# A change to a kernel

A Trainium2 kernel in Tile for eight cores. Each change is traced through the code before it is run; then its result is given, and at the end why.

## The inputs

From the reference program:

~~~python
D_MODEL = 2048
BATCH = 1
SEQ = 256
DEPTH = 2
HEAD_DIM = 64
N_Q_HEADS = 16
N_KV_HEADS = 4
Q_PER_KV = N_Q_HEADS // N_KV_HEADS
ATTN_WIDTH = N_Q_HEADS * HEAD_DIM
KV_WIDTH = N_KV_HEADS * HEAD_DIM
WINDOW = 128
BLOCK = 128
ROPE_THETA = 10000.0
SGU_GROUPS = 8
SGU_GROUP_DIM = 128
SGU_WIDTH = SGU_GROUPS * SGU_GROUP_DIM
CHUNK = 128
N_BRANCHES = 2
D_FF = ((-(-8 * D_MODEL // 3) + 255) // 256) * 256
IN_WIDTH = ATTN_WIDTH + 2 * KV_WIDTH + 2 * SGU_WIDTH + N_BRANCHES * D_MODEL
EPS = 1e-6
kernel_name = "hybrid_gated_swa_sgu_block"
_drawn_inputs = setup_float32
def setup_float32(seed: int = 0) -> dict:
    key = jax.random.key(0)
    ks = jax.random.split(key, 17)
    D = D_MODEL
    def nrm(k, shape, scale):
        return jax.random.normal(k, shape, jnp.float32) * scale
    return {
        "x": nrm(ks[0], (BATCH, SEQ, D), 1.0),
        "mix_norm": 1.0 + nrm(ks[1], (DEPTH, D), 0.02),
        "w_in": nrm(ks[2], (DEPTH, D, IN_WIDTH), D ** -0.5),
        "q_norm": 1.0 + nrm(ks[3], (DEPTH, HEAD_DIM), 0.02),
        "k_norm": 1.0 + nrm(ks[4], (DEPTH, HEAD_DIM), 0.02),
        "sinks": nrm(ks[5], (DEPTH, N_Q_HEADS), 0.5),
        "sgu_ln_g": 1.0 + nrm(ks[6], (DEPTH, SGU_WIDTH), 0.02),
        "sgu_ln_b": nrm(ks[7], (DEPTH, SGU_WIDTH), 0.02),
        "w_spatial": nrm(ks[8], (DEPTH, SGU_GROUPS, CHUNK, CHUNK), 0.5 * CHUNK ** -0.5),
        "b_spatial": 1.0 + nrm(ks[9], (DEPTH, SGU_GROUPS, CHUNK), 0.02),
        "w_attn_branch": nrm(ks[10], (DEPTH, ATTN_WIDTH, D), ATTN_WIDTH ** -0.5),
        "w_sgu_branch": nrm(ks[11], (DEPTH, SGU_WIDTH, D), SGU_WIDTH ** -0.5),
        "w_out": nrm(ks[12], (DEPTH, D, D), D ** -0.5),
        "ffn_norm": 1.0 + nrm(ks[13], (DEPTH, D), 0.02),
        "w_gate": nrm(ks[14], (DEPTH, D, D_FF), D ** -0.5),
        "w_up": nrm(ks[15], (DEPTH, D, D_FF), D ** -0.5),
        "w_down": nrm(ks[16], (DEPTH, D_FF, D), D_FF ** -0.5),
    }
def setup_float32(seed=0):
    import zlib
    import numpy as np
    out = dict(_drawn_inputs(seed))
    spreads = {}
    factors = {'mix_norm': 4.044,
     'q_norm': 8.0,
     'k_norm': 8.0,
     'sinks': 197.044,
     'sgu_ln_g': 24.456,
     'sgu_ln_b': 24.146,
     'b_spatial': 5.525,
     'ffn_norm': 10.292}
    for name, (base, spread) in spreads.items():
        noise = np.random.default_rng([zlib.crc32(name.encode()), seed]).standard_normal(out[name].shape)
        drawn = base * np.exp(spread * noise) if base else spread * noise
        out[name] = __import__('jax').numpy.asarray(drawn.astype(out[name].dtype))
    for name, factor in factors.items():
        out[name] = (out[name] * factor).astype(out[name].dtype)
    return out
def setup_inputs():
    return {k: jnp.asarray(v).astype(jnp.bfloat16) for k, v in setup_float32(0).items()}
~~~

## The kernel

This version passes the check below. Parts that the changes do not touch are left out, as marked.

~~~python
import math
import re
import numpy as np
import ml_dtypes
import concourse.bass as bass
from concourse import mybir
A3 = ("core_a", "core_b", "hbm")
BF = mybir.dt.bfloat16
F32 = mybir.dt.float32
I32 = mybir.dt.int32
U16 = mybir.dt.uint16
ALU = mybir.AluOpType
AF = mybir.ActivationFunctionType
AX = mybir.AxisListType
EPS = 1e-6
ALL = [list(range(8))]
GELU_C = math.sqrt(0.044715)
GELU_K = math.sqrt(2.0 / math.pi)
FFCH = ((0, 384), (384, 320))
def input_shard_spec():
    return {
        "sgu_ln_g": (None, A3),
# ... lines 23 to 49 left out
def kernel(tc, ins, outs):
    nc = tc.nc
    out = outs[0]
    consts_d = nc.inline_tensor(_tables().view(np.uint16), name="c_tables")
    V, S, G, T = nc.vector, nc.scalar, nc.gpsimd, nc.tensor
    SYNC = mybir.DependencyInfo(mybir.DependencyClass.Sync, mybir.DependencyReason.DATA)
    with tc.sbuf_pool(name="wp", bufs=1) as wp, tc.sbuf_pool(name="cp", bufs=1) as cp, \
# ... lines 57 to 59 left out
        pid = nc.sync.partition_id()
# ... lines 61 to 63 left out
        def wload(o, i):
            d = nc.sync.dma_start(out=o, in_=i)
            shape = i.shape
            us = 2.0 * float(np.prod(shape)) / 333e3 * (2 if shape[-1] < 256 else 1)
            ahead = 0.0
            for e, t in reversed(chain):
                ahead += t
                if ahead >= pace[0]:
                    tc.add_manual_dep(d.ins, e.ins.name, SYNC, reason="pace")
                    break
            chain.append((d, us))
            return d
        mhalf = cp.tile([128, 3], F32, name="mhalf")
        G.memset(mhalf[:], -0.5)
        consts = cp.tile([128, 896], U16, name="consts")
        S.dma_start(out=consts[:, 0:128], in_=consts_d[:, 0:128])
        g0r = cp.tile([16, 128], BF, name="g0r")
        S.dma_start(out=g0r[:], in_=ins["mix_norm"][0, :].rearrange("(t p) -> t p", p=128))
        gcr = cp.tile([6, 128], BF, name="gcr")
        xt = []
        for h in range(2):
            t = xp.tile([128, 2048], BF, name=f"xt{h}")
            wload(t[:], ins["x"][0, 128 * h:128 * h + 128, :])
            xt.append(t)
        ident = consts[:, 0:128].bitcast(BF)
# ... lines 89 to 91 left out
        def bload(src, shape, name, q=G):
            n = int(np.prod(shape))
            t = cp.tile([128, n], BF, name=name)
            q.dma_start(out=t[:], in_=src.partition_broadcast(128))
            if len(shape) == 1:
                return t
            return [t[:, i * shape[1]:(i + 1) * shape[1]] for i in range(shape[0])]
        qw = bload(ins["q_norm"][:, :].flatten(), (2, 64), "qw")
        kw = bload(ins["k_norm"][:, :].flatten(), (2, 64), "kw")
        lg, lb, snk = [], [], []
        w_sp = cp.tile([128, 2, 128], BF, name="w_sp")
        bs = cp.tile([128, 2], BF, name="bs")
        def load_tables():
            nc.sync.dma_start(out=consts[:, 128:640], in_=consts_d[:, 128:640])
        def load_small():
            nc.sync.dma_start(out=consts[:, 640:896], in_=consts_d[:, 640:896])
            snk.extend(bload(ins["sinks"][:, :].flatten(), (2, 2), "snk", nc.sync))
            nc.sync.dma_start(out=w_sp[:], in_=ins["w_spatial"][:, 0].rearrange("l i j -> i l j"))
            lg.extend(bload(ins["sgu_ln_g"][:, :].flatten(), (2, 128), "lg", nc.sync))
            lb.extend(bload(ins["sgu_ln_b"][:, :].flatten(), (2, 128), "lb", nc.sync))
            nc.sync.dma_start(out=gcr[0:4, :], in_=ins["ffn_norm"][:, :].rearrange("l (t p) -> (l t) p", p=128))
            nc.sync.dma_start(out=gcr[4:6, :], in_=ins["mix_norm"][1, bass.ds(pid * 256, 256)].rearrange("(t p) -> t p", p=128))
            nc.sync.dma_start(out=bs[:], in_=ins["b_spatial"][:, 0, :].rearrange("l i -> i l"))
        wd5 = wp.tile([128, 2048], BF, name="wd_5")
        V.memset(wd5[64:128, :], 0.0)
        hTt = [sp.tile([128, 6, 128], BF, name=f"hT{h}") for h in range(2)]
        for h in range(2):
            V.memset(hTt[h][64:128, 5, :], 0.0)
        wsT = []
        W = {}
        def load_mix(l):
            wi = ins["w_in"][l].rearrange("(t p) c -> p t c", p=128)
            w1 = []
            for kh in range(2):
                t = wp.tile([128, 8, 512], BF, name=f"w1_{kh}")
                ks = slice(8 * kh, 8 * kh + 8)
                for q in range(2):
                    kq, kd = slice(8 * kh + 4 * q, 8 * kh + 4 * q + 4), slice(4 * q, 4 * q + 4)
                    wload(t[:, kd, 0:128], wi[:, kq, bass.ds(pid * 128, 128)])
                    wload(t[:, kd, 128:192], wi[:, kq, bass.ds((pid // 2) * 64 + 1024, 64)])
                    wload(t[:, kd, 192:256], wi[:, kq, bass.ds((pid // 2) * 64 + 1280, 64)])
                    wload(t[:, kd, 256:384], wi[:, kq, bass.ds(pid * 128 + 1536, 128)])
                    wload(t[:, kd, 384:512], wi[:, kq, bass.ds(pid * 128 + 2560, 128)])
                    if l == 0 and kh == 0 and q == 0:
                        load_tables()
                w1.append(t)
            if l == 0:
                load_small()
            wg = []
            for kh in range(2):
                t = wp.tile([128, 8, 512], BF, name=f"wg_{kh}")
                for q in range(4):
                    kq, kd = slice(8 * kh + 2 * q, 8 * kh + 2 * q + 2), slice(2 * q, 2 * q + 2)
                    wload(t[:, kd, 0:256], wi[:, kq, bass.ds(pid * 256 + 3584, 256)])
                    wload(t[:, kd, 256:512], wi[:, kq, bass.ds(pid * 256 + 5632, 256)])
                wg.append(t)
            wa = wp.tile([128, 8, 256], BF, name="wa")
            for q in range(3):
                ks = slice(3 * q, min(3 * q + 3, 8))
                wload(wa[:, ks], ins["w_attn_branch"][l].rearrange("(t p) c -> p t c", p=128)[:, ks])
            ws = wp.tile([128, 8, 256], BF, name="ws")
            for q in range(3):
                ks = slice(3 * q, min(3 * q + 3, 8))
                wload(ws[:, ks], ins["w_sgu_branch"][l].rearrange("(t p) c -> p t c", p=128)[:, ks])
            wo = []
            wov = ins["w_out"][l].rearrange("(t p) c -> p t c", p=128)
            for kh in range(2):
                t = wp.tile([128, 8, 256], BF, name=f"wo_{kh}")
                for q in range(3):
                    k0, k1 = 3 * q, min(3 * q + 3, 8)
                    wload(t[:, k0:k1], wov[:, 8 * kh + k0:8 * kh + k1, :])
                wo.append(t)
            W[l] = dict(w1=w1, wg=wg, wa=wa, ws=ws, wo=wo)
        def load_gu(l):
            wgt, wup = [], []
            gv = ins["w_gate"][l].rearrange("(t p) c -> p t c", p=128)
            uv = ins["w_up"][l].rearrange("(t p) c -> p t c", p=128)
            for q in range(4):
                t = wp.tile([128, 4, 704], BF, name=f"wgt_{q}")
                u = wp.tile([128, 4, 704], BF, name=f"wup_{q}")
                for z in range(4):
                    wload(t[:, z], gv[:, 4 * q + z, :])
                    wload(u[:, z], uv[:, 4 * q + z, :])
                wgt.append(t)
                wup.append(u)
            W[l].update(wgt=wgt, wup=wup)
        def load_down(l):
            wd = [wp.tile([128, 2048], BF, name=f"wd_{q}") for q in range(5)] + [wd5]
            for z in range(2):
                for q in range(6):
                    n = 128 if q < 5 else 64
                    zs = slice(1024 * z, 1024 * z + 1024)
                    wload(wd[q][0:n, zs], ins["w_down"][l, 128 * q:128 * q + n, zs])
            W[l].update(wd=wd)
        def rms(ssq, tag):
            m = sp.tile([128, 1], F32, name="m_" + tag)
            G.tensor_scalar(m[:], ssq, 1.0 / 2048.0, EPS, ALU.mult, ALU.add)
            r = sp.tile([128, 1], F32, name="r_" + tag)
            G.tensor_tensor(r[:], m[:], mhalf[:, 0:1], ALU.pow)
            return m, r
        e1s = [xp.tile([128, 2, 128], BF, name=f"e1s{h}") for h in range(2)]
        e1d = [xp.tile([128, 8, 2, 128], BF, name=f"e1d{h}") for h in range(2)]
        e2s = [xp.tile([128, 2, 128], BF, name=f"e2s{h}") for h in range(2)]
        e2d = [xp.tile([128, 8, 2, 128], BF, name=f"e2d{h}") for h in range(2)]
        e3s = [xp.tile([128, 264], BF, name=f"e3s{h}") for h in range(2)]
        e3d = [xp.tile([128, 8, 264], BF, name=f"e3d{h}") for h in range(2)]
        e4s = xt
        e4d = e1d
        e5s = [xp.tile([128, 264], BF, name=f"e5s{h}") for h in range(2)]
        e5d = [xp.tile([128, 8, 264], BF, name=f"e5d{h}") for h in range(2)]
        shared = [t[:].bitcast(U16) if t.shape[-1] == 264 else t[:] for d in (e1d, e2d, e3d, e5d) for t in d]
        with tc.collective(replica_groups=ALL, shared_outs=shared, sems=21) as cc:
            sems = list(cc.sems)
            for h in range(2):
                G.memset(e3s[h][:], 0.0)
                G.memset(e5s[h][:], 0.0)
            g0p = pt.tile([128, 16], BF, name="ptr")
            T.transpose(g0p[:], g0r[:], ident[0:16, 0:16])
            g0 = cp.tile([128, 16], F32, name="g0")
            V.tensor_copy(g0[:], g0p[:])
# ... lines 212 to 217 left out
            for h in range(2):
                for q in range(4):
                    p = pt.tile([128, 4, 128], BF, name="ptr")
# ... lines 221 to 231 left out
                ssq = sp.tile([128, 1], F32, name=f"ssq0{h}")
                S.activation(sq, xt[h][:], AF.Square, accum_out=ssq[:])
                mr0.append(rms(ssq[:], f"x{h}"))
                t = xp.tile([128, 256], F32, name=f"xown{h}")
# ... lines 236 to 238 left out
            gcol = cp.tile([128, 6], F32, name="gcol")
            tril = cp.tile([128, 128], BF, name="tril")
            bsft = cp.tile([128, 2], F32, name="bsft")
            def small_consts(l):
                if l == 0:
                    G.tensor_copy(bsft[:], bs[:])
                t = cp.tile([128, 2], F32, name=f"nsnk{l}")
                G.tensor_scalar(t[:], snk[l], -1.0, None, ALU.mult)
                nsnk.append(t)
                bsf.append(bsft[:, l:l + 1])
            def rope_tables(l):
                cl, sl = [], []
                for h in range(2):
                    ct = cp.tile([128, 3, 64], F32, name=f"ct{h}")
                    st = cp.tile([128, 3, 64], F32, name=f"st{h}")
                    for j0, n, w in ((0, 2, qw[l]), (2, 1, kw[l])):
                        bc = lambda a: a.unsqueeze(1).broadcast_to([128, n, a.shape[-1]])
                        G.tensor_tensor(ct[:, j0:j0 + n, :], bc(rope[:, h, 0:64]), bc(w), ALU.mult)
                        G.tensor_tensor(st[:, j0:j0 + n, 0:32], bc(rope[:, h, 64:96]), bc(w[:, 32:64]), ALU.mult)
                        G.tensor_tensor(st[:, j0:j0 + n, 32:64], bc(rope[:, h, 96:128]), bc(w[:, 0:32]), ALU.mult)
                    cl.append(ct)
                    sl.append(st)
                CT.append(cl)
                ST.append(sl)
            def spatial_mask(l):
                wm = sp.tile([128, 128], BF, name="wspm")
                if l == 0:
                    G.tensor_scalar(tril[:], mask_a, -1.0, None, ALU.is_ge)
                G.tensor_tensor(wm[:], w_sp[:, l, :], tril[:], ALU.mult)
                return wm
            def spatial(l, wm):
                p = pt.tile([128, 128], BF, name="ptr")
                T.transpose(p[:], wm[:], ident)
                t = cp.tile([128, 128], BF, name=f"wsT{l}")
                S.activation(t[:], p[:], AF.Copy)
                wsT.append(t)
            def exchange(dst, src, h, **kw):
                recv = sems.pop(0)
                inc = cc.remote_dma_broadcast_einops(dst, src, remote_sem=recv, **kw)
                cc.wait_inc(recv, inc, acquire=[dst])
            def norm_columns():
                p = pt.tile([128, 6], BF, name="ptr")
                T.transpose(p[:], gcr[:], ident[0:6, 0:6])
                V.tensor_copy(gcol[:], p[:])
            def x_ready(h, j0, es, ed, add):
                xg = sp.tile([128, 256], BF, name=f"xgn{h}")
                V.tensor_tensor(xg[:], x_own[h][:], add, ALU.add)
                sq = sp.tile([128, 256], BF, name="sqn")
# ... lines 287 to 289 left out
                p = pt.tile([128, 2, 128], BF, name="ptr")
                for j in range(2):
                    T.transpose(p[:, j, :], xg[:, 128 * j:128 * j + 128], ident)
                V.tensor_tensor(es[h][:, 0:256].rearrange("p (a b) -> p a b", a=2), p[:],
                                gcol[:, j0:j0 + 2].unsqueeze(2).broadcast_to([128, 2, 128]), ALU.mult)
                exchange(ed[h][:].bitcast(U16), es[h][:].bitcast(U16), h, repeat="R p f -> S p R f")
            def norm_stat(ed, h, tag):
                s = sp.tile([128, 1], F32, name="ss_" + tag)
                v = ed[h][:, :, 256:258].bitcast(F32).rearrange("p a b -> p (a b)")
                V.tensor_reduce(s[:], v, AX.X, ALU.add)
                return rms(s[:], tag)
            st = {}
            def xk(h, k):
                return e5d[h][:, k // 2, 128 * (k % 2):128 * (k % 2) + 128]
            def s1(l, h):
                w = W[l]["w1"]
                p = pb.tile([128, 512], F32, name="pbig")
                d = st[l, h] = dict(p=p)
                for k in range(16):
                    T.matmul(p[:], lhsT=xk(h, k), rhs=w[k // 8][:, k % 8, :], start=k == 0, stop=k == 15)
                    if k % 4 == 3:
                        yield
                    if k == 7:
                        m, r = mr0[h] if l == 0 else norm_stat(e5d, h, f"a{h}")
                        d["r"] = r
                        sq = d["sq"] = sp.tile([128, 3, 65], F32, name=f"sqk{h}")
                        G.tensor_scalar(sq[:, :, 64], m[:].broadcast_to([128, 3]), 64.0 * EPS, None, ALU.mult)
                        d["rc"] = sp.tile([128, 1], F32, name=f"rc{h}")
                        G.tensor_scalar(d["rc"][:], r[:], GELU_C, None, ALU.mult)
                        d["hr"] = sp.tile([128, 1], F32, name=f"hr{h}")
                        G.tensor_scalar(d["hr"][:], r[:], 0.5, None, ALU.mult)
            def mixer(l, h):
                d = st[l, h]
                p, r, sq = d["p"], d["r"], d["sq"]
                ct, sn = CT[l][h], ST[l][h]
                nb = 1 + h
                nk = 128 * nb
                S.activation(sq[:, :, 0:64], p[:, 0:192].rearrange("p (a b) -> p a b", a=3), AF.Square)
                ss = sp.tile([128, 3], F32, name=f"ssk{h}")
                V.tensor_reduce(ss[:], sq[:], AX.X, ALU.add)
                rs = sp.tile([128, 3], F32, name=f"rs{h}")
                G.tensor_tensor(rs[:, 2:3], ss[:, 2:3], mhalf[:, 0:1], ALU.pow)
                G.tensor_tensor(rs[:, 0:2], ss[:, 0:2], mhalf[:, 0:2], ALU.pow)
                rp = sp.tile([128, 2], F32, name=f"rp{h}")
                G.tensor_scalar(rp[:], rs[:, 0:2], 0.125, None, ALU.mult)
                rn = sp.tile([128, 2], F32, name=f"rn{h}")
                G.tensor_scalar(rn[:], rs[:, 0:2], -0.125, None, ALU.mult)
                pq = p[:, 0:192].rearrange("p (a b) -> p a b", a=3)
                qa = sp.tile([128, 3, 64], F32, name=f"qa{h}")
                V.tensor_tensor(qa[:], pq, ct[:], ALU.mult)
                qb = sp.tile([128, 3, 64], F32, name=f"qb{h}")
                V.tensor_tensor(qb[:, :, 0:32], pq[:, :, 32:64], sn[:, :, 0:32], ALU.mult)
                V.tensor_tensor(qb[:, :, 32:64], pq[:, :, 0:32], sn[:, :, 32:64], ALU.mult)
                yield
                V.tensor_tensor(qa[:, 2, :], qa[:, 2, :], qb[:, 2, :], ALU.add)
                qr = sp.tile([128, 3, 64], BF, name=f"qr{h}")
                V.tensor_tensor(qr[:, 0:2, :], qa[:, 0:2, :], qb[:, 0:2, :], ALU.add)
                yield
                c2 = sp.tile([128, 256], F32, name=f"c2{h}")
                S.activation(qr[:, 2, :], qa[:, 2, :], AF.Copy, scale=rs[:, 2:3])
                S.activation(c2[:], p[:, 256:512], AF.Square, scale=d["rc"][:])
                yield
                z = sp.tile([128, 256], F32, name=f"z{h}")
                S.activation(z[:], p[:, 256:512], AF.Copy, scale=r[:])
                v = sp.tile([128, 64], BF, name=f"vt{h}")
                S.activation(v[:], p[:, 192:256], AF.Copy, scale=r[:])
                d["v"] = v
                yield
                tp = pt.tile([128, 3, 128], BF, name="ptr")
                for j in range(3):
                    T.transpose(tp[0:64, j, :], qr[:, j, :], ident)
                qk = sp.tile([64, 3, 128], BF, name=f"qkT{h}")
                V.tensor_copy(qk[:], tp[0:64])
                d["qk"] = qk
                sc = pt.tile([128, 2, nk], F32, name="ptr")
                T.matmul(sc[:], lhsT=ident, rhs=(mask_a, mask_b)[h].unsqueeze(1).broadcast_to([128, 2, nk]),
                         start=True, stop=False, skip_group_check=True)
                yield
                V.scalar_tensor_tensor(c2[:], c2[:], 1.0, z[:], ALU.add, ALU.mult)
                S.activation(c2[:], c2[:], AF.Tanh, scale=GELU_K)
                yield
                for hd in range(2):
                    for b in range(nb):
                        T.matmul(sc[:, hd, 128 * b:128 * b + 128], lhsT=qk[:, hd, :],
                                 rhs=st[l, h - nb + 1 + b]["qk"][:, 2, :],
                                 start=False, stop=True, skip_group_check=True)
                mx = sp.tile([128, 2], F32, name=f"mx{h}")
                V.tensor_reduce(mx[:], sc[:], AX.X, ALU.max)
                nm = sp.tile([128, 2], F32, name=f"nm{h}")
                V.tensor_tensor(nm[:], mx[:], rn[:], ALU.mult)
                yield
                V.tensor_tensor(nm[:], nm[:], nsnk[l][:], ALU.min)
                pr = sp.tile([128, 2, nk], BF, name=f"pr{h}")
                den = sp.tile([128, 2], F32, name=f"den{h}")
                es = sp.tile([128, 2], F32, name=f"es{h}")
                for hd in range(2):
                    S.activation(pr[:, hd, :], sc[:, hd, :], AF.Exp, bias=nm[:, hd:hd + 1], scale=rp[:, hd:hd + 1],
                                 accum_out=den[:, hd:hd + 1])
                V.tensor_tensor(es[:], nm[:], nsnk[l][:], ALU.subtract)
                S.activation(es[:], es[:], AF.Exp)
                gl = sp.tile([128, 256], F32, name=f"gl{h}")
                V.scalar_tensor_tensor(gl[:, 128:256], c2[:, 128:256], 1.0, z[:, 128:256], ALU.add, ALU.mult)
                bn = sp.tile([128, 6], F32, name=f"bn{h}")
                V.bn_stats(bn[:], gl[:, 128:256])
                mv = sp.tile([128, 2], F32, name=f"mv{h}")
                V.bn_aggr(mv[:], bn[:])
                lr = sp.tile([128, 1], F32, name=f"lr{h}")
                G.tensor_scalar(lr[:], mv[:, 1:2], 4.0 * EPS, None, ALU.add)
                G.tensor_tensor(lr[:], lr[:], mhalf[:, 0:1], ALU.pow)
                vc = gl[:, 128:256]
                V.scalar_tensor_tensor(vc, gl[:, 128:256], mv[:, 0:1], lg[l], ALU.subtract, ALU.mult)
                yield
                V.tensor_tensor(den[:], den[:], es[:], ALU.add)
                V.reciprocal(den[:], den[:])
                for hd in range(2):
                    V.tensor_scalar(pr[:, hd, :], pr[:, hd, :], den[:, hd:hd + 1], None, ALU.mult)
                yield
                vn = sp.tile([128, 128], BF, name=f"vn{h}")
                V.scalar_tensor_tensor(vn[:], vc, lr[:], lb[l], ALU.mult, ALU.add)
                sps = pt.tile([128, 128], F32, name="ptr")
                T.matmul(sps[:], lhsT=wsT[l][:], rhs=vn[:], start=True, stop=True)
                V.scalar_tensor_tensor(gl[:, 0:128], c2[:, 0:128], 1.0, z[:, 0:128], ALU.add, ALU.mult)
                yield
                tp = pt.tile([128, 2, nk], BF, name="ptr")
                for hd in range(2):
                    for b in range(nb):
                        T.transpose(tp[:, hd, 128 * b:128 * b + 128], pr[:, hd, 128 * b:128 * b + 128], ident)
                pT = sp.tile([128, 2, nk], BF, name=f"pT{h}")
                V.tensor_copy(pT[:], tp[:])
                yield
                so = sp.tile([128, 128], BF, name=f"so{h}")
                V.scalar_tensor_tensor(so[:], sps[:], bsf[l], gl[:, 0:128], ALU.add, ALU.mult)
                op = pt.tile([128, 128], F32, name="ptr")
                for hd in range(2):
                    for b in range(nb):
                        T.matmul(op[64 * hd:64 * hd + 64, :], lhsT=st[l, h - nb + 1 + b]["v"][:],
                                 rhs=pT[:, hd, 128 * b:128 * b + 128], start=b == 0, stop=b == nb - 1)
                tq = pt.tile([128, 128], BF, name="ptr")
                T.transpose(tq[:], so[:], ident)
                V.tensor_copy(e1s[h][:, 0, :], op[:])
                S.activation(e1s[h][:, 1, :], tq[:], AF.Copy, scale=0.5)
                exchange(e1d[h][:], e1s[h][:], h, repeat="R p a f -> S p R a f")
            def gates(l, h):
                w = W[l]["wg"]
                p = pb.tile([128, 512], F32, name="pbig")
                for k in range(16):
                    T.matmul(p[:], lhsT=xk(h, k), rhs=w[k // 8][:, k % 8, :], start=k == 0, stop=k == 15)
                    if k % 2 == 1 and k < 15:
                        yield
                t = sp.tile([128, 512], F32, name=f"tg{h}")
                S.activation(t[:], p[:], AF.Tanh, scale=st[l, h]["hr"][:])
                st[l, h]["tg"] = t
            def s2(l, h):
                w, tg = W[l], st[l, h]["tg"]
                mg = sp.tile([128, 2, 256], BF, name=f"mg{h}")
                for j in range(2):
                    p = pt.tile([128, 256], F32, name="ptr")
# ... lines 447 to 453 left out
                tp = pt.tile([128, 2, 128], F32, name="ptr")
# ... lines 455 to 459 left out
            def s3(l, h):
                w = W[l]
                p = pt.tile([128, 256], F32, name="ptr")
                for k in range(16):
                    T.matmul(p[:], lhsT=e2d[h][:, k // 2, k % 2, :], rhs=w["wo"][k // 8][:, k % 8, :],
                             start=k == 0, stop=k == 15)
                yield
                yield from x_ready(h, 2 * l, e3s, e3d, p[:])
            def s4(l, h):
# ... lines 469 to 471 left out
                def flip(i):
                    c0, n = FFCH[i]
                    k0, nf = c0 // 128, n // 128
                    hb = hbs[i]
                    tp = pt.tile([128, 3, 128], BF, name="ptr")
                    for j in range(nf):
                        T.transpose(tp[:, j, :], hb[:, 128 * j:128 * j + 128], ident)
                    if n % 128:
                        T.transpose(tp[0:64, nf, :], hb[:, 128 * nf:128 * nf + 64], ident)
                    S.activation(t6[:, k0:k0 + nf, :], tp[:, 0:nf, :], AF.Copy)
                    if n % 128:
                        V.tensor_copy(t6[0:64, k0 + nf, :], tp[0:64, nf, :])
                order = ((0, 0, 12), (1, 0, 12), (0, 12, 16), (1, 12, 16)) if l == h == 0 else ((0, 0, 16), (1, 0, 16))
                ps = {}
                for i, k0, k1 in order:
                    c0, n = FFCH[i]
                    if i not in ps:
                        ps[i] = [pt.tile([128, n], F32, name="ptr") if (l, h, i) == (0, 1, 0) else pb.tile([128, n], F32, name="pbig")
                                 for _ in range(2)]
                    for k in range(k0, k1):
# ... lines 492 to 494 left out
                        if i == 0 and k == 7:
                            _, r = norm_stat(e3d, h, f"f{h}")
                            hr = sp.tile([128, 1], F32, name=f"fr{h}")
                            G.tensor_scalar(hr[:], r[:], 0.5, None, ALU.mult)
                            hr2 = sp.tile([128, 1], F32, name=f"fr2{h}")
                            G.tensor_tensor(hr2[:], hr[:], r[:], ALU.mult)
                        if i == 1 and k == (13 if l == h == 0 else 11):
                            flip(0)
                        if k % 2 == 1 and k < 15:
                            yield
                    if k1 == 16:
                        t = sq2.tile([128, 384], F32, name="fft")[:, 0:n]
                        S.activation(t, ps[i][0][:], AF.Tanh, scale=hr[:])
                        V.scalar_tensor_tensor(t, t, 1.0, ps[i][0][:], ALU.add, ALU.mult)
                        hb = sq2.tile([128, n], BF, name=f"ffh{h}{c0}")
                        V.scalar_tensor_tensor(hb[:], t, hr2[:], ps[i][1][:], ALU.mult, ALU.mult)
                        hbs.append(hb)
                        yield
                flip(1)
                st[l, h]["hT"] = t6
            def s5(l, h):
                w, hT = W[l], hTt[h]
                last = l == 1 and h == 1
                for c in range(4):
                    p = pb.tile([128, 512], F32, name="pbig")
                    for k in range(6):
                        rhs = w["wd"][k][:, 512 * c:512 * c + 512]
                        if last:
                            rhs = w["wd"][k][:].rearrange("p (s z f) -> p z s f", s=8, z=2)[:, c // 2, 4 * (c % 2):4 * (c % 2) + 4]
                        T.matmul(p[:], lhsT=hT[:, k, :], rhs=rhs, start=k == 0, stop=k == 5)
                        if k == 2:
                            yield
                    if c % 2 or (l == 0 and h == 1):
                        S.activation(e4s[h][:, 512 * c:512 * c + 512], p[:], AF.Copy)
                    else:
                        V.tensor_copy(e4s[h][:, 512 * c:512 * c + 512], p[:])
                    if last and c % 2:
                        z = c // 2
                        exchange(e4d[h][:].rearrange("p r a f -> p a r f")[:, z], e4s[h][:, 1024 * z:1024 * z + 1024].rearrange("p (s c) -> p s c", s=8), h,
                                 rearrange="R p S c -> S p R c")
                    if c < 3:
                        yield
                if not last:
                    exchange(e4d[h][:].rearrange("p r a f -> p r (a f)"), e4s[h][:].rearrange("p (s c) -> p s c", s=8), h,
                             rearrange="R p S c -> S p R c")
            def s6(l, h):
                if l == 1 and h == 0:
                    p = sp.tile([128, 256], F32, name="c20")
                    V.tensor_reduce(p[:], e4d[h][:].rearrange("p r a f -> p (a f) r"), AX.X, ALU.add)
                elif l == 1:
                    p = pt.tile([128, 256], F32, name="ptr")
# ... lines 546 to 550 left out
                else:
                    p = pt.tile([128, 256], F32, name="ptr")
                    for k in range(8):
                        T.matmul(p[:], lhsT=ident, rhs=e4d[h][:, k].rearrange("p a f -> p (a f)"), start=k == 0, stop=k == 7)
                if l == 0:
                    yield
                    yield from x_ready(h, 4, e5s, e5d, p[:])
                else:
                    o = e2s[h]
                    V.tensor_tensor(o[:].rearrange("p a b -> p (a b)"), x_own[h][:], p[:], ALU.add)
                    exchange(e2d[h][:], o[:], h, repeat="R p a f -> S p R a f")
                    nc.sync.dma_start(out=out[0, 128 * h:128 * h + 128, :],
                                      in_=e2d[h][:].rearrange("p r a f -> p (r a f)"))
                yield
            rope_tables(0)
            kinds = dict(S1=s1, MX=mixer, G=gates, S2=s2, S3=s3, S4=s4, S5=s5, S6=s6)
            live = {}
            def warm(n):
                p = pb.tile([128, 512], F32, name="pbig")
                for _ in range(n):
                    T.matmul(p[:], lhsT=ident, rhs=xt[0][:, 0:512], start=True, stop=True)
            def go(plan):
                for tok in plan.split():
                    if tok[0] == "D":
                        warm(int(tok[1:]))
                        continue
                    kind, l, h, n = re.fullmatch(r"(S\d|MX|G)([01])([AB])(\d*)", tok).groups()
                    key = kind, int(l), "AB".index(h)
                    if key not in live:
                        live[key] = kinds[kind](*key[1:])
                    for _ in range(int(n) if n else 99):
                        if next(live[key], "end") == "end":
                            break
            E = mybir.EngineType
            with tc.manual_schedule(engines={E.PE, E.DVE, E.Activation, E.Pool}):
                go("S10A1 S10B1 S10A1 S10B1 S10A1 S10B1 S10A MX0A2")
                wm = spatial_mask(0)
                small_consts(0)
                go("S10B MX0B1 MX0A2 D3 MX0A1 MX0B1 MX0A1")
                spatial(0, wm)
                small_consts(1)
                go("D2 MX0A2 MX0B1 G0A4 MX0B2 MX0A3 G0A1 MX0A MX0B2 G0A2 MX0B1 G0A MX0B1 S20A1 MX0B1 S20A1 MX0B1 S20A MX0B G0B")
                norm_columns()
                rope_tables(1)
                go("S30A2 S20B1 S30A S20B1 S20B")
                pace[0] = 2.4
                load_mix(1)
                go("S40A4 S30B2 S40A2 S30B S40A7 S40B1 S40A1 S40B2 S40A2 S40B3 S40A S50A S40B5")
                wm = spatial_mask(1)
                go("S60A2 S40B2 S60A S40B3")
                pace[0] = 2.4
                load_gu(1)
                go("S50B1 S11A2 S40B S11A MX1A2")
                spatial(1, wm)
                go("MX1A2 S50B1 G1A1 MX1A2 S50B1 MX1A2 S50B2 MX1A1 S50B1 MX1A2 G1A1 MX1A S50B")
                pace[0] = 1.9
                load_down(1)
                go("G1A S21A2 S60B1 S21A S60B1 S60B D6 S31A2 S11B1 S31A S11B")
                go("MX1B4 S41A2 G1B1 MX1B2 S41A1 MX1B1 MX1B1 S41A3 MX1B1 MX1B1 MX1B1 S41A1 MX1B S41A1 G1B S21B2 S41A1 S21B S41A7"
                   " S31B2 S41A S51A1 S31B S51A5 S41B16 S51A S41B S51B4 S61A S51B S61B")
~~~

## The check

Each version is built for the chip and then run in the instruction-level simulator with its race detector on. The run must end, and the outputs must be finite and agree with the reference within bounds. A version can fail by a data race, a semaphore race, a deadlock, NaN or inf, wrong values, a read of memory that it has not written, or a refusal by the build. The simulator fills memory that was never written with NaN and refuses most reads of bytes that still belong to an earlier tile. Tile gives a tile its slot at its first write; tiles of one tag take their slots in the order in which the code first writes them, while other ready work may be reordered; a deadlock over slots is found when the kernel is built. The race detector takes semaphore waits and drains, with what follows from them, as order. Queue order serves between TensorE's matmuls and transposes, except in the row-tile case below; on another engine it does not order a compute instruction's write after an earlier compute instruction's read, whatever the distance. It also counts as data races, when nothing orders them, two engines on one PSUM bank and 32-partition quadrant, reads included; two matmuls from different row tiles of one tiling mode into one bank and quadrant; and two Pool instructions in which different Q7 cores both read or both write the same 16 partitions, the cores being counted from each operand's start partition. A wait on an engine's compute instruction covers its earlier compute instructions. Most reads of SBUF or PSUM bytes last written under another tensor's name are refused, padding included.

## Change 1, to the kernel above

~~~diff
--- before.py
+++ after.py
@@ -104,7 +104,6 @@
         def load_tables():
             nc.sync.dma_start(out=consts[:, 128:640], in_=consts_d[:, 128:640])
         def load_small():
-            nc.sync.dma_start(out=consts[:, 640:896], in_=consts_d[:, 640:896])
             snk.extend(bload(ins["sinks"][:, :].flatten(), (2, 2), "snk", nc.sync))
             nc.sync.dma_start(out=w_sp[:], in_=ins["w_spatial"][:, 0].rearrange("l i j -> i l j"))
             lg.extend(bload(ins["sgu_ln_g"][:, :].flatten(), (2, 128), "lg", nc.sync))
@@ -121,22 +120,19 @@
         W = {}
         def load_mix(l):
             wi = ins["w_in"][l].rearrange("(t p) c -> p t c", p=128)
-            w1 = []
-            for kh in range(2):
-                t = wp.tile([128, 8, 512], BF, name=f"w1_{kh}")
-                ks = slice(8 * kh, 8 * kh + 8)
-                for q in range(2):
-                    kq, kd = slice(8 * kh + 4 * q, 8 * kh + 4 * q + 4), slice(4 * q, 4 * q + 4)
-                    wload(t[:, kd, 0:128], wi[:, kq, bass.ds(pid * 128, 128)])
-                    wload(t[:, kd, 128:192], wi[:, kq, bass.ds((pid // 2) * 64 + 1024, 64)])
-                    wload(t[:, kd, 192:256], wi[:, kq, bass.ds((pid // 2) * 64 + 1280, 64)])
-                    wload(t[:, kd, 256:384], wi[:, kq, bass.ds(pid * 128 + 1536, 128)])
-                    wload(t[:, kd, 384:512], wi[:, kq, bass.ds(pid * 128 + 2560, 128)])
-                    if l == 0 and kh == 0 and q == 0:
+            w1 = [wp.tile([128, 8, 512], BF, name=f"w1_{kh}") for kh in range(2)]
+            qkv = ((0, 128, pid * 128), (128, 64, (pid // 2) * 64 + 1024), (192, 64, (pid // 2) * 64 + 1280))
+            uv = ((256, 128, pid * 128 + 1536), (384, 128, pid * 128 + 2560))
+            for part in (qkv, uv):
+                for q in range(4):
+                    for c, n, src in part:
+                        wload(w1[q // 2][:, 4 * (q % 2):4 * (q % 2) + 4, c:c + n], wi[:, 4 * q:4 * q + 4, bass.ds(src, n)])
+                    if l == 0 and part is qkv and q == 0:
                         load_tables()
-                w1.append(t)
-            if l == 0:
-                load_small()
+                    if l == 0 and part is uv and q == 0:
+                        load_small()
+                if l == 0 and part is qkv:
+                    nc.sync.dma_start(out=consts[:, 640:896], in_=consts_d[:, 640:896])
             wg = []
             for kh in range(2):
                 t = wp.tile([128, 8, 512], BF, name=f"wg_{kh}")
@@ -200,7 +196,7 @@
         e5s = [xp.tile([128, 264], BF, name=f"e5s{h}") for h in range(2)]
         e5d = [xp.tile([128, 8, 264], BF, name=f"e5d{h}") for h in range(2)]
         shared = [t[:].bitcast(U16) if t.shape[-1] == 264 else t[:] for d in (e1d, e2d, e3d, e5d) for t in d]
-        with tc.collective(replica_groups=ALL, shared_outs=shared, sems=21) as cc:
+        with tc.collective(replica_groups=ALL, shared_outs=shared, sems=25) as cc:
             sems = list(cc.sems)
             for h in range(2):
                 G.memset(e3s[h][:], 0.0)
@@ -303,10 +299,10 @@
                 return e5d[h][:, k // 2, 128 * (k % 2):128 * (k % 2) + 128]
             def s1(l, h):
                 w = W[l]["w1"]
-                p = pb.tile([128, 512], F32, name="pbig")
+                p = pb.tile([128, 256], F32, name="pbig")
                 d = st[l, h] = dict(p=p)
                 for k in range(16):
-                    T.matmul(p[:], lhsT=xk(h, k), rhs=w[k // 8][:, k % 8, :], start=k == 0, stop=k == 15)
+                    T.matmul(p[:], lhsT=xk(h, k), rhs=w[k // 8][:, k % 8, 0:256], start=k == 0, stop=k == 15)
                     if k % 4 == 3:
                         yield
                     if k == 7:
@@ -318,7 +314,50 @@
                         G.tensor_scalar(d["rc"][:], r[:], GELU_C, None, ALU.mult)
                         d["hr"] = sp.tile([128, 1], F32, name=f"hr{h}")
                         G.tensor_scalar(d["hr"][:], r[:], 0.5, None, ALU.mult)
-            def mixer(l, h):
+            def s1z(l, h):
+                w = W[l]["w1"]
+                p = pb.tile([128, 256], F32, name="pbig")
+                st[l, h]["pz"] = p
+                for k in range(16):
+                    T.matmul(p[:], lhsT=xk(h, k), rhs=w[k // 8][:, k % 8, 256:512], start=k == 0, stop=k == 15)
+                    if k % 4 == 3:
+                        yield
+            def sgu(l, h):
+                d = st[l, h]
+                p, r = d["pz"], d["r"]
+                c2 = sp.tile([128, 256], F32, name=f"c2{h}")
+                S.activation(c2[:], p[:], AF.Square, scale=d["rc"][:])
+                z = sp.tile([128, 256], F32, name=f"z{h}")
+                S.activation(z[:], p[:], AF.Copy, scale=r[:])
+                yield
+                V.scalar_tensor_tensor(c2[:], c2[:], 1.0, z[:], ALU.add, ALU.mult)
+                S.activation(c2[:], c2[:], AF.Tanh, scale=GELU_K)
+                yield
+                gl = sp.tile([128, 256], F32, name=f"gl{h}")
+                V.scalar_tensor_tensor(gl[:, 128:256], c2[:, 128:256], 1.0, z[:, 128:256], ALU.add, ALU.mult)
+                bn = sp.tile([128, 6], F32, name=f"bn{h}")
+                V.bn_stats(bn[:], gl[:, 128:256])
+                mv = sp.tile([128, 2], F32, name=f"mv{h}")
+                V.bn_aggr(mv[:], bn[:])
+                lr = sp.tile([128, 1], F32, name=f"lr{h}")
+                G.tensor_scalar(lr[:], mv[:, 1:2], 4.0 * EPS, None, ALU.add)
+                G.tensor_tensor(lr[:], lr[:], mhalf[:, 0:1], ALU.pow)
+                vc = gl[:, 128:256]
+                V.scalar_tensor_tensor(vc, gl[:, 128:256], mv[:, 0:1], lg[l], ALU.subtract, ALU.mult)
+                V.scalar_tensor_tensor(gl[:, 0:128], c2[:, 0:128], 1.0, z[:, 0:128], ALU.add, ALU.mult)
+                yield
+                vn = sp.tile([128, 128], BF, name=f"vn{h}")
+                V.scalar_tensor_tensor(vn[:], vc, lr[:], lb[l], ALU.mult, ALU.add)
+                sps = pt.tile([128, 128], F32, name="ptr")
+                T.matmul(sps[:], lhsT=wsT[l][:], rhs=vn[:], start=True, stop=True)
+                yield
+                so = sp.tile([128, 128], BF, name=f"so{h}")
+                V.scalar_tensor_tensor(so[:], sps[:], bsf[l], gl[:, 0:128], ALU.add, ALU.mult)
+                tq = pt.tile([128, 128], BF, name="ptr")
+                T.transpose(tq[:], so[:], ident)
+                S.activation(e1s[h][:, 1, :], tq[:], AF.Copy, scale=0.5)
+                exchange(e1d[h][:, :, 1, :], e1s[h][:, 1, :], h, repeat="R p f -> S p R f")
+            def attn(l, h):
                 d = st[l, h]
                 p, r, sq = d["p"], d["r"], d["sq"]
                 ct, sn = CT[l][h], ST[l][h]
@@ -345,12 +384,8 @@
                 qr = sp.tile([128, 3, 64], BF, name=f"qr{h}")
                 V.tensor_tensor(qr[:, 0:2, :], qa[:, 0:2, :], qb[:, 0:2, :], ALU.add)
                 yield
-                c2 = sp.tile([128, 256], F32, name=f"c2{h}")
                 S.activation(qr[:, 2, :], qa[:, 2, :], AF.Copy, scale=rs[:, 2:3])
-                S.activation(c2[:], p[:, 256:512], AF.Square, scale=d["rc"][:])
-                yield
-                z = sp.tile([128, 256], F32, name=f"z{h}")
-                S.activation(z[:], p[:, 256:512], AF.Copy, scale=r[:])
+                yield
                 v = sp.tile([128, 64], BF, name=f"vt{h}")
                 S.activation(v[:], p[:, 192:256], AF.Copy, scale=r[:])
                 d["v"] = v
@@ -365,9 +400,6 @@
                 T.matmul(sc[:], lhsT=ident, rhs=(mask_a, mask_b)[h].unsqueeze(1).broadcast_to([128, 2, nk]),
                          start=True, stop=False, skip_group_check=True)
                 yield
-                V.scalar_tensor_tensor(c2[:], c2[:], 1.0, z[:], ALU.add, ALU.mult)
-                S.activation(c2[:], c2[:], AF.Tanh, scale=GELU_K)
-                yield
                 for hd in range(2):
                     for b in range(nb):
                         T.matmul(sc[:, hd, 128 * b:128 * b + 128], lhsT=qk[:, hd, :],
@@ -387,28 +419,11 @@
                                  accum_out=den[:, hd:hd + 1])
                 V.tensor_tensor(es[:], nm[:], nsnk[l][:], ALU.subtract)
                 S.activation(es[:], es[:], AF.Exp)
-                gl = sp.tile([128, 256], F32, name=f"gl{h}")
-                V.scalar_tensor_tensor(gl[:, 128:256], c2[:, 128:256], 1.0, z[:, 128:256], ALU.add, ALU.mult)
-                bn = sp.tile([128, 6], F32, name=f"bn{h}")
-                V.bn_stats(bn[:], gl[:, 128:256])
-                mv = sp.tile([128, 2], F32, name=f"mv{h}")
-                V.bn_aggr(mv[:], bn[:])
-                lr = sp.tile([128, 1], F32, name=f"lr{h}")
-                G.tensor_scalar(lr[:], mv[:, 1:2], 4.0 * EPS, None, ALU.add)
-                G.tensor_tensor(lr[:], lr[:], mhalf[:, 0:1], ALU.pow)
-                vc = gl[:, 128:256]
-                V.scalar_tensor_tensor(vc, gl[:, 128:256], mv[:, 0:1], lg[l], ALU.subtract, ALU.mult)
                 yield
                 V.tensor_tensor(den[:], den[:], es[:], ALU.add)
                 V.reciprocal(den[:], den[:])
                 for hd in range(2):
                     V.tensor_scalar(pr[:, hd, :], pr[:, hd, :], den[:, hd:hd + 1], None, ALU.mult)
-                yield
-                vn = sp.tile([128, 128], BF, name=f"vn{h}")
-                V.scalar_tensor_tensor(vn[:], vc, lr[:], lb[l], ALU.mult, ALU.add)
-                sps = pt.tile([128, 128], F32, name="ptr")
-                T.matmul(sps[:], lhsT=wsT[l][:], rhs=vn[:], start=True, stop=True)
-                V.scalar_tensor_tensor(gl[:, 0:128], c2[:, 0:128], 1.0, z[:, 0:128], ALU.add, ALU.mult)
                 yield
                 tp = pt.tile([128, 2, nk], BF, name="ptr")
                 for hd in range(2):
@@ -417,18 +432,13 @@
                 pT = sp.tile([128, 2, nk], BF, name=f"pT{h}")
                 V.tensor_copy(pT[:], tp[:])
                 yield
-                so = sp.tile([128, 128], BF, name=f"so{h}")
-                V.scalar_tensor_tensor(so[:], sps[:], bsf[l], gl[:, 0:128], ALU.add, ALU.mult)
                 op = pt.tile([128, 128], F32, name="ptr")
                 for hd in range(2):
                     for b in range(nb):
                         T.matmul(op[64 * hd:64 * hd + 64, :], lhsT=st[l, h - nb + 1 + b]["v"][:],
                                  rhs=pT[:, hd, 128 * b:128 * b + 128], start=b == 0, stop=b == nb - 1)
-                tq = pt.tile([128, 128], BF, name="ptr")
-                T.transpose(tq[:], so[:], ident)
                 V.tensor_copy(e1s[h][:, 0, :], op[:])
-                S.activation(e1s[h][:, 1, :], tq[:], AF.Copy, scale=0.5)
-                exchange(e1d[h][:], e1s[h][:], h, repeat="R p a f -> S p R a f")
+                exchange(e1d[h][:, :, 0, :], e1s[h][:, 0, :], h, repeat="R p f -> S p R f")
             def gates(l, h):
                 w = W[l]["wg"]
                 p = pb.tile([128, 512], F32, name="pbig")
@@ -481,7 +491,8 @@
                     S.activation(t6[:, k0:k0 + nf, :], tp[:, 0:nf, :], AF.Copy)
                     if n % 128:
                         V.tensor_copy(t6[0:64, k0 + nf, :], tp[0:64, nf, :])
-                order = ((0, 0, 12), (1, 0, 12), (0, 12, 16), (1, 12, 16)) if l == h == 0 else ((0, 0, 16), (1, 0, 16))
+                outer = l == h == 0
+                order = [(i, k, k + 2) for k in range(0, 16, 2) for i in range(2)] if outer else [(0, 0, 16), (1, 0, 16)]
                 ps = {}
                 for i, k0, k1 in order:
                     c0, n = FFCH[i]
@@ -498,7 +509,7 @@
                             G.tensor_scalar(hr[:], r[:], 0.5, None, ALU.mult)
                             hr2 = sp.tile([128, 1], F32, name=f"fr2{h}")
                             G.tensor_tensor(hr2[:], hr[:], r[:], ALU.mult)
-                        if i == 1 and k == (13 if l == h == 0 else 11):
+                        if i == 1 and k == 11 and not outer:
                             flip(0)
                         if k % 2 == 1 and k < 15:
                             yield
@@ -510,8 +521,9 @@
                         V.scalar_tensor_tensor(hb[:], t, hr2[:], ps[i][1][:], ALU.mult, ALU.mult)
                         hbs.append(hb)
                         yield
+                if outer:
+                    flip(0)
                 flip(1)
-                st[l, h]["hT"] = t6
             def s5(l, h):
                 w, hT = W[l], hTt[h]
                 last = l == 1 and h == 1
@@ -563,10 +575,10 @@
                                       in_=e2d[h][:].rearrange("p r a f -> p (r a f)"))
                 yield
             rope_tables(0)
-            kinds = dict(S1=s1, MX=mixer, G=gates, S2=s2, S3=s3, S4=s4, S5=s5, S6=s6)
+            kinds = dict(S1=s1, SZ=s1z, AT=attn, SG=sgu, G=gates, S2=s2, S3=s3, S4=s4, S5=s5, S6=s6)
             live = {}
             def warm(n):
-                p = pb.tile([128, 512], F32, name="pbig")
+                p = pt.tile([128, 512], F32, name="ptr")
                 for _ in range(n):
                     T.matmul(p[:], lhsT=ident, rhs=xt[0][:, 0:512], start=True, stop=True)
             def go(plan):
@@ -574,7 +586,7 @@
                     if tok[0] == "D":
                         warm(int(tok[1:]))
                         continue
-                    kind, l, h, n = re.fullmatch(r"(S\d|MX|G)([01])([AB])(\d*)", tok).groups()
+                    kind, l, h, n = re.fullmatch(r"(S\d|SZ|AT|SG|G)([01])([AB])(\d*)", tok).groups()
                     key = kind, int(l), "AB".index(h)
                     if key not in live:
                         live[key] = kinds[kind](*key[1:])
@@ -583,28 +595,29 @@
                             break
             E = mybir.EngineType
             with tc.manual_schedule(engines={E.PE, E.DVE, E.Activation, E.Pool}):
-                go("S10A1 S10B1 S10A1 S10B1 S10A1 S10B1 S10A MX0A2")
+                go("S10A1 S10B1 S10A1 S10B1 S10A1 S10B1 S10A AT0A2 S10B")
                 wm = spatial_mask(0)
                 small_consts(0)
-                go("S10B MX0B1 MX0A2 D3 MX0A1 MX0B1 MX0A1")
+                go("AT0B1 SZ0A1 SZ0B1 AT0A2 AT0B1 AT0A1 SZ0A1 SZ0B1 AT0B2 AT0A1 AT0B1")
                 spatial(0, wm)
                 small_consts(1)
-                go("D2 MX0A2 MX0B1 G0A4 MX0B2 MX0A3 G0A1 MX0A MX0B2 G0A2 MX0B1 G0A MX0B1 S20A1 MX0B1 S20A1 MX0B1 S20A MX0B G0B")
                 norm_columns()
+                go("AT0A1 AT0B1 SZ0A1 SZ0B1 AT0A1 AT0B1 SZ0A SG0A1 AT0A1 SZ0B SG0B1 AT0B1 AT0A SG0A1 AT0B1 SG0A1 AT0B SG0B1 G0A3"
+                   " SG0A1 SG0B1 G0A1 SG0A G0A1 SG0B1 G0A1 SG0B G0A G0B2 S20A1 G0B4 S20A1 S20A G0B S20B2 S20B")
                 rope_tables(1)
-                go("S30A2 S20B1 S30A S20B1 S20B")
+                go("S30A2 D4 S30A S30B1 S40A2 S30B1 S30B S40A4 S40B2 S40A2 S40B2 S40A2 S40B1 S40A2 S40B1 S40A2 S40B1 S40A2")
                 pace[0] = 2.4
                 load_mix(1)
-                go("S40A4 S30B2 S40A2 S30B S40A7 S40B1 S40A1 S40B2 S40A2 S40B3 S40A S50A S40B5")
+                go("S40B4 S40A S50A S40B5")
                 wm = spatial_mask(1)
                 go("S60A2 S40B2 S60A S40B3")
                 pace[0] = 2.4
                 load_gu(1)
-                go("S50B1 S11A2 S40B S11A MX1A2")
+                go("S50B1 S11A2 S40B S11A AT1A2")
                 spatial(1, wm)
-                go("MX1A2 S50B1 G1A1 MX1A2 S50B1 MX1A2 S50B2 MX1A1 S50B1 MX1A2 G1A1 MX1A S50B")
+                go("SZ1A2 AT1A2 SZ1A1 AT1A1 SZ1A SG1A1 AT1A1 S50B1 SG1A1 AT1A1 S50B1 SG1A1 AT1A1 S50B1 AT1A1 SG1A1 S50B1 AT1A SG1A S50B")
                 pace[0] = 1.9
                 load_down(1)
-                go("G1A S21A2 S60B1 S21A S60B1 S60B D6 S31A2 S11B1 S31A S11B")
-                go("MX1B4 S41A2 G1B1 MX1B2 S41A1 MX1B1 MX1B1 S41A3 MX1B1 MX1B1 MX1B1 S41A1 MX1B S41A1 G1B S21B2 S41A1 S21B S41A7"
-                   " S31B2 S41A S51A1 S31B S51A5 S41B16 S51A S41B S51B4 S61A S51B S61B")
+                go("G1A S21A2 S60B1 S21A S60B1 S60B D6 S31A2 S11B1 S31A S11B AT1B2 SZ1B2 AT1B2 SZ1B1 AT1B1 SZ1B SG1B1 AT1B1 S41A1 SG1B1"
+                   " AT1B1 S41A1 SG1B1 AT1B1 S41A1 AT1B1 SG1B1 S41A1 AT1B SG1B G1B S41A2 S21B2 S41A1 S21B S41A7 S31B2 S41A S51A1 S31B S51A5"
+                   " S41B16 S51A S41B S51B4 S61A S51B S61B")
~~~

### Trace

1. The hunks, in order.
 - `load_small` loses the `consts[:, 640:896]` load.
 - `load_mix` fills `w1_0`/`w1_1` by column part (`qkv`, then `uv`) over four k quarters. `load_small()` moves into `uv`, q 0, and the `consts` load follows `qkv`.
 - `sems` goes from 21 to 25.
 - `s1` accumulates columns 0:256 only. The new `s1z` accumulates 256:512 into a second `pbig` tile.
 - `mixer` becomes `sgu` and `attn`, each exchanging one half of `e1d[h]`.
 - `s4` for (0,0) alternates its two chunks every two k, with both flips at the end. `st[l, h]["hT"]` goes.
 - `warm` takes `ptr` instead of `pbig`. The kinds, regex and plans change.

2. Loads. For q = 0, 1, 2, 3 the target is `w1[q // 2]`, rows 0:4, 4:8, 0:4, 4:8, from source rows 4q:4q+4. The `qkv` columns are 0:128, 128:192 and 192:256; the `uv` columns are 256:384 and 384:512. Together they cover all 8 x 512 of both tiles, with the same source offsets as the removed lines. `load_tables` still brings 128:640, and `consts[:, 640:896]` is loaded once for l == 0. `load_small` still runs inside `load_mix(0)`, so the lists `snk`, `lg` and `lb` are filled before the plan uses them. The call of `load_mix(0)` is left out. Later readers of the masks, `gcr` and `w_sp` depend on these DMAs through their tiles. No byte loses its writer.

3. Does 25 match the exchanges? Before: mixer 4, s2 4 (its call is left out), s3 4, s5 3 + 2 = 5, s6 4, giving 21, which agrees with the old constant. The mixer's 4 become 4 in `attn` plus 4 in `sgu`, giving 25. Each `sems.pop(0)` still gets its own semaphore, so no two increments share a wait.

4. Shapes of the half exchanges. `e1d[h][:, :, 1, :]` is [128, 8, 128] and `e1s[h][:, 1, :]` is [128, 128]. The pattern `R p f -> S p R f` is the one `x_ready` uses with [128, 8, 264] and [128, 264]. A strided destination view of this same storage is already used in the last `s5` (`[:, z]`). The two halves are disjoint bytes.

5. Can a half arrive while a peer still uses the storage, since `e4d = e1d`?
 - Layer 1, half h: `sgu` reads `pz`, made from `xk(h, k)` over all eight senders of `e5d[h]`. Each sender issued its e5 after `p` was formed from its `e4d[h]`. `attn` depends on the same through `p`. So every peer's read of `e4d[h]` precedes either half.
 - The e4 writes follow s4, hence e3d from all cores, hence their s3 over e2d, hence each core's s2, which reads `e1d[h]`. In the plan `S20A1` stands after both `AT0A` and `SG0A`, and `S20B2` after both B parts. The order is closed by the receive chain for both halves.

6. Segments. `attn` has nine yields, ten segments; `sgu` has four yields, five segments; `s1z` has four yields after its k groups.
 - AT0A: 2, then 4, 5, 6, then 7, 8, 9, 10. AT0B: 1, 2, 4, 5, then 6 to 10. B's sixth segment reads A's `qk`, set in A's fifth, issued earlier in the plan. B's tenth reads A's `v`, set in A's fourth.
 - SG0A1 follows the complete `SZ0A`, and SG0B1 the complete `SZ0B`. Segment 4 reads `wsT[0]`, appended by `spatial(0, wm)` before that plan.
 - AT1A: 2, 4, 5, 6, 7, 8, 9, 10. SG1A starts after `SZ1A` ends; `spatial(1, wm)` is earlier. AT1B and SG1B also count to 10 and 5, with `SZ1B` complete before `SG1B1`.
 - `d["rc"]`, `d["r"]` and `d["hr"]` are set after k == 7 of `s1`, which for each half ends before the same half's `sgu` starts.
 No name is read before it is set.

7. Could `pbig` deadlock? The pool size is left out, but the old s4 (0,0) held two `pbig` for each of two chunks, so at least four slots exist. Layer 0: s1A, s1B, pzA and pzB make four. The next is `G0A3`; by then A's and B's fourth segments (last reads of `p`) and both SG first segments (last reads of `pz`) are issued. None of these needs a later PE instruction. Then S40A holds four from its first two segments; what runs beside it is S30B and S40B's first chunk, both on `ptr`, and `warm` now uses `ptr` as well.

8. S40A in detail: pairs (0,0,2), (1,0,2), ..., (0,14,16), (1,14,16). Fourteen segments end at odd k < 15; the fifteenth and sixteenth end after the two activations. The plan gives 2 + 4 + 2 + 2 + 2 + 2 + 2 = 16, so all four banks' readers are issued. S40B has had 2 + 2 + 1 + 1 + 1 = 7; `S40B4` finishes chunk 0 and opens chunk 1 with two `pbig`. `S40A` then flips both chunks, with both `hbs` entries present, and `S50A` follows. `hr` comes from i == 0, k == 7, long before its use. The matmul lines are left out; the old order also split the k range, and the printed loop variables are the same. S40B's seventeenth segment falls in `S40B2`, before `S50B1`.

9. Layer 1 `pbig`: S50B, s1A and pzA are at most three. In the B part, s1B is released by AT segment 4 and pzB by SG segment 1, before `S41A1` takes two. G1B is a third, finished before chunk 1 opens. Nothing exceeds four.

10. `ptr`: scA and scB live from segment 5 to 7, with `spatial` and `norm_columns` between. Each of those frees at once through a copy that follows it, and the preceding `tp` tiles already have their copies issued. That is two held and one or two short ones. `sps` is held from SG segment 4 to 5 beside at most `op`. During S40B's chunk 0 two `ptr` are held and no other is opened until `S40B4` has issued their reads. `warm` in [128, 512] fp32 is 2 KiB, one bank, and its matmul and the next occupants' first writes all contract over 128 partitions, so TensorE order serves between them.

11. PSUM groups: each new accumulator has its own tile, so no second `start=True` falls in a live group's bank. The Trainium skill's PSUM page says such a start would clear the whole bank's bits over its quadrants; separate banks close this.

12. `st[l, h]["hT"]` has no printed reader: `s5` takes `hTt[h]`. That `t6` is this tile stands on a left-out line. `e1s` halves are written by VectorE and ScalarE, each before its own exchange. `rope_tables(1)` still stands after both first AT segments, the last readers of `ct` and `st`.

13. Weighing: no step ended in a fault. The riskiest new access is the separate remote write of each `e1d` half over storage that was `e4d`; it is closed by `xk(h, k)` reading all senders' e5, each sent after that core's s6 read. Left-out pool sizes and the inner s2 and s4 lines leave some doubt. The forecast is that the version passes.

Verdict before the run: it passes the check (chance of passing: 86 in 100).

### Result

The version passed the check.

## Why change 1 passed

A near version read memory that it had not written, or went out of bounds:

~~~text
concourse.bass_interp.WorkerFailure: Worker process crashed during simulation: 1 (exit code 1), 2 (exit code 1), 3 (exit code 1), 4 (exit code 1), 5 (exit code 1), 6 (exit code 1), 7 (exit code 1), 8 (exit code 1)
Worker 1 raised RuntimeError: Attempt to read data for sbuf tensor hT0_138 (id: 17) accessed memory that's uninitialized
(The other workers' errors are in this exception's `raised`, and on stderr.)
~~~

From that version to this one:

~~~diff
--- before.py
+++ after.py
@@ -522,6 +522,7 @@
                         hbs.append(hb)
                         yield
+                if outer:
+                    flip(0)
                 flip(1)
-                st[l, h]["hT"] = t6
             def s5(l, h):
                 w, hT = W[l], hTt[h]
~~~

The easiest place to lose bytes was the reworked `s4` for l == h == 0. The condition `if i == 1 and k == 11 and not outer:` now suppresses the early flip there. The block `if outer:` / `flip(0)` before `flip(1)` has to replace it.

`flip(0)` uses `FFCH[0] = (0, 384)`, so it writes chunks 0 to 2 of `t6`. `flip(1)` uses `(384, 320)`: chunks 3 and 4, then rows 0:64 of chunk 5. `V.memset(hTt[h][64:128, 5, :], 0.0)` fills the other rows of chunk 5. `s5` then reads `hT[:, k, :]` for k = 0 to 5, all six chunks.

In the near version no `flip(0)` is issued for l == h == 0, since the early call is suppressed and the late one is missing, so chunks 0 to 2 of `hT0` had no writer before `S50A`. The message names that tile: "sbuf tensor hT0_138 ... uninitialized". The reader is likely the first `s5` matmul of half A.

The rule is the check's: most reads of NaN-filled memory that nothing wrote are refused. The added lines put `flip(0)` after both entries of `hbs` exist and before `S50A`. The deleted `st[l, h]["hT"] = t6` has no printed reader, since `s5` takes `hTt[h]`.

On a chip. No chip run of this version is shown, and a pass in the simulator leaves that open.

The trace in hindsight. The forecast was right. Step 8 decided it: "`S40A` then flips both chunks, with both `hbs` entries present, and `S50A` follows". It did not list which chunks of `hT0` each flip writes, but it placed both flips before `S50A`, and the first of them is what the near version lacked; step 13 ranked the `e1d` halves as riskiest.

The counts hold when redone: 21 and 25 semaphores, ten and five segments, 2+4+2+2+2+2+2 = 16.

Steps 8 and 12 leaned on left-out lines of `s4`, where `t6` is bound; the message naming `hT0` fits that binding. The pass also settles, for the simulator, the left-out pool sizes and the s2 lines step 13 doubted.

To carry over. When a loop order changes and a conditional call is suppressed for one case, list which slices of its output tile every remaining call writes, and compare that with all slices the consumer reads.
